# A change to a kernel

A Trainium2 kernel in Tile. Each change is traced through the code before it is run; then its result is given, and at the end why.

## The inputs

From the reference program:

~~~python
D_MODEL = 1024
BATCH = 1
SEQ = 2048
DEPTH = 1
MIX_WIDTH = D_MODEL
SB_WIDTH = D_MODEL // 2
SB_HEADS = 8
SB_HEAD_DIM = SB_WIDTH // SB_HEADS
POOL_WIDTH = MIX_WIDTH - SB_WIDTH
POOL_WINDOWS = (2, 4, 8, 16)
POOL_GROUPS = len(POOL_WINDOWS)
POOL_GROUP_DIM = POOL_WIDTH // POOL_GROUPS
IN_WIDTH = 3 * SB_WIDTH + POOL_WIDTH
D_FF = -(-8 * D_MODEL // (3 * 256)) * 256
Q_BLOCK = 128
N_MOD = 6
EPS = 1e-6
kernel_name = "hybrid_stickbreak_pool_block"
_drawn_inputs = setup_inputs
def setup_inputs(seed: int = 0) -> dict:
    key = jax.random.key(seed)
    ks = jax.random.split(key, 16)
    f32 = jnp.float32
    def nrm(k, shape, fan_in):
        return jax.random.normal(k, shape, f32) * fan_in ** -0.5
    def gain(k):
        return 1.0 + 0.05 * jax.random.normal(k, (DEPTH, D_MODEL), f32)
    return {
        "x": jax.random.normal(ks[0], (BATCH, SEQ, D_MODEL), f32),
        "c": jax.random.normal(ks[1], (BATCH, D_MODEL), f32),
        "w_cond": nrm(ks[2], (DEPTH, D_MODEL, N_MOD * D_MODEL), D_MODEL),
        "b_cond": 0.01 * jax.random.normal(ks[3], (DEPTH, N_MOD * D_MODEL), f32),
        "g_mix_pre": gain(ks[4]),
        "g_mix_post": gain(ks[5]),
        "w_in": nrm(ks[6], (DEPTH, D_MODEL, IN_WIDTH), D_MODEL),
        "w_pool": nrm(ks[7], (DEPTH, POOL_GROUPS, POOL_GROUP_DIM, POOL_GROUP_DIM), POOL_GROUP_DIM),
        "pool_scale": 1.0 + 0.1 * jax.random.normal(ks[8], (DEPTH, POOL_WIDTH), f32),
        "w_out": nrm(ks[9], (DEPTH, MIX_WIDTH, D_MODEL), MIX_WIDTH),
        "g_ffn_pre": gain(ks[10]),
        "g_ffn_post": gain(ks[11]),
        "w_gate": nrm(ks[12], (DEPTH, D_MODEL, D_FF), D_MODEL),
        "w_up": nrm(ks[13], (DEPTH, D_MODEL, D_FF), D_MODEL),
        "w_down": nrm(ks[14], (DEPTH, D_FF, D_MODEL), D_FF),
    }
def setup_inputs(seed=0):
    import zlib
    import numpy as np
    out = dict(_drawn_inputs(seed))
    spreads = {}
    factors = {'b_cond': 3.724}
    for name, (base, spread) in spreads.items():
        noise = np.random.default_rng([zlib.crc32(name.encode()), seed]).standard_normal(out[name].shape)
        drawn = base * np.exp(spread * noise) if base else spread * noise
        out[name] = __import__('jax').numpy.asarray(drawn.astype(out[name].dtype))
    for name, factor in factors.items():
        out[name] = (out[name] * factor).astype(out[name].dtype)
    return out
~~~

## The kernel

This version passes the check below. Parts that the changes do not touch are left out, as marked.

~~~python
from contextlib import ExitStack
import concourse.bass as bass
import concourse.tile as tile
from concourse import mybir
from concourse.masks import make_identity
from concourse._compat import with_exitstack
F32 = mybir.dt.float32
F32R = mybir.dt.float32r
AF = mybir.ActivationFunctionType
ALU = mybir.AluOpType
ET = mybir.EngineType
PSUM = bass.MemoryType.PSUM
DRAM = bass.MemoryType.DRAM
P = 128
S = 2048
D = 1024
KC = D // P
HEADS = 8
DH = 64
SBW = 512
NG = 4
DFF = 2816
NF = DFF // P
TB = 512
NTB = S // TB
NT = S // P
EPS = 1e-6
NEG = -1e30
YGAP = 3
LAG = 2
# ... lines 31 to 37 stand in the diff
    nc = tc.nc
    xf = x[0]
    of = out[0]
    w_cond, w_in, w_out = w_cond[0], w_in[0], w_out[0]
    w_gate, w_up, w_down = w_gate[0], w_up[0], w_down[0]
    w_pool = w_pool[0]
    def raw(ap):
        return ap.bitcast(F32)
    def split(hi, lo, src, low=nc.vector):
        nc.scalar.copy(hi, src)
        low.tensor_tensor(lo, src, raw(hi), ALU.subtract)
    def rows(w):
        return w.rearrange("(kc p) n -> p kc n", p=P)
    def mm3(ps, terms, first=True, last=True):
        n = len(terms)
        for i, ((lh, ll), (rh, rl)) in enumerate(terms):
            nc.tensor.matmul(ps, lh, rh, start=first and i == 0, stop=False)
            nc.tensor.matmul(ps, lh, rl, start=False, stop=False)
            nc.tensor.matmul(ps, ll, rh, start=False, stop=last and i == n - 1)
    def open_pool(stack, name, bufs=1, side=None):
        kw = {"side": side} if side else {}
        return stack.enter_context(tc.tile_pool(name=name, bufs=bufs, reuse_waits="tile", **kw))
    dram = ctx.enter_context(tc.tile_pool(name="dram", bufs=1, space=DRAM))
    const = ctx.enter_context(tc.tile_pool(name="const", bufs=1))
    def dt(name, shape):
        return dram.tile(shape, F32, tag=name, name=name)
    qd = [[dt(f"qd{i}_{tb}", [2, P, TB]) for tb in range(NTB)] for i in range(4)]
    kd = [[dt(f"kd{i}_{tb}", [2, P, TB]) for tb in range(NTB)] for i in range(4)]
    vd = [dt(f"vd{i}", [TB, HEADS, P]) for i in range(NTB)]
    mtd = [dt(f"mtd{i}", [KC, P, TB]) for i in range(NTB)]
# ... lines 68 to 73 stand in the diff
    ident = const.tile([P, P], F32, tag="ident", name="ident")
    make_identity(nc, ident)
    mhalf = const.tile([P, 1], F32, tag="mhalf", name="mhalf")
    nc.vector.memset(mhalf, -0.5)
    mods = {n: const.tile([P, KC], F32, tag=n, name=n) for n in ("am", "bm", "af", "bf")}
    fx = None
    def ft(tag, name, shape=(P, TB)):
        return fx.tile(list(shape), F32, tag=tag, bufs=FT[tag], name=name)
    def rstd_of(pool, ss, name):
        v = pool.tile([P, 1], F32, tag="rs_v", bufs=2, name=f"{name}_v")
        nc.vector.tensor_scalar(v, ss, 1.0 / D, EPS, ALU.mult, ALU.add)
        r = pool.tile([P, 1], F32, tag="rs_r", bufs=2, name=f"{name}_r")
        nc.gpsimd.tensor_tensor(r, v, mhalf, ALU.pow)
        return r
    def modulated_t(pool, new_ps, xs, a, b, name):
        for half in range(2):
            pt = new_ps(f"{name}_pt{half}")
            for j in range(4):
                kc = 4 * half + j
                nc.tensor.transpose(pt[:, j * P:(j + 1) * P], xs[:, kc * P:(kc + 1) * P], ident)
            h32 = ft("tr", f"{name}_h{half}", (P, 4, P)) if pool is fx else pool.tile([P, 4, P], F32, tag="h32", bufs=4, name=f"{name}_h{half}")
            for j in range(4):
                kc = 4 * half + j
                if half:
                    nc.scalar.activation(h32[:, j, :], pt[:, j * P:(j + 1) * P], AF.Identity,
                                         bias=b[:, kc:kc + 1], scale=a[:, kc:kc + 1])
                else:
                    nc.vector.tensor_scalar(h32[:, j, :], pt[:, j * P:(j + 1) * P],
                                            a[:, kc:kc + 1], b[:, kc:kc + 1], ALU.mult, ALU.add)
            yield slice(4 * half, 4 * half + 4), h32
    ph1 = ExitStack()
    order = ExitStack()
    order.enter_context(tc.manual_schedule(engines={ET.PE, ET.Activation, ET.DVE, ET.Pool}))
    psp = ph1.enter_context(tc.tile_pool(name="ps1", bufs=2, space=PSUM, reuse_waits="tile"))
    c1 = open_pool(ph1, "c1")
    wst = open_pool(ph1, "wst", bufs=2)
    up = open_pool(ph1, "up")
# ... lines 111 to 113 left out
    def mm_ps(name, alone=False):
        turn[0] += 1
        return z_ps(name) if turn[0] % 2 and not alone else psum("mm", 1, name)
# ... lines 117 to 133 left out
    cs = c1.tile([P, KC], F32, tag="cs", name="cs")
# ... lines 135 to 137 left out
    hts = ExitStack()
    ha = open_pool(hts, "ha", side="right")
    hb = open_pool(hts, "hb", side="right")
    pro = ExitStack()
    hc = open_pool(pro, "hc", side="right")
    tokp = open_pool(pro, "tok", bufs=2, side="right")
    condst = ExitStack()
    cond = open_pool(condst, "cond", bufs=2, side="right")
    ht = {}
    lows = []
    c_sb = cond.tile([P, KC], F32, tag="c", bufs=1, name="c_sb")
# ... lines 149 to 155 left out
    nc.vector.tensor_tensor(cs, cs, c_sb, ALU.mult)
# ... lines 157 to 160 left out
    def cond_step(acc, part, kc):
        wc = cond.tile([P, D], F32, tag="wc", bufs=4, name=f"wc{part}_{kc}")
        nc.sync.dma_start(wc, wc_rows[:, kc, part * D:(part + 1) * D])
        if kc == 0:
            nc.vector.tensor_scalar_mul(acc, wc, cs[:, 0:1])
        elif part > 1 and kc % 2:
            nc.scalar.mul(wc, wc, cs[:, kc:kc + 1])
            nc.gpsimd.tensor_tensor(acc, acc, wc, ALU.add)
        else:
            nc.vector.scalar_tensor_tensor(acc, wc, cs[:, kc:kc + 1], acc, ALU.mult, ALU.add)
    def new_acc(part):
        return cond.tile([P, D], F32, tag="acc", bufs=2, name=f"acc{part}")
    def column_part(acc, part, dst):
        ps = t_ps(f"cp{part}")
        for kc in range(KC):
            nc.tensor.matmul(ps[:, kc:kc + 1], acc[:, kc * P:(kc + 1) * P], ones[:, 0:1],
                             start=True, stop=True)
        nc.vector.tensor_tensor(dst, ps[:, 0:KC], colv[:, part * KC:(part + 1) * KC], ALU.add)
    def scale_part(acc, part, dst, g0):
        column_part(acc, part, dst)
        nc.vector.scalar_tensor_tensor(dst, dst, 1.0, colv[:, g0:g0 + KC], ALU.add, ALU.mult)
    def gate_part(acc, part, g_post, dst):
        g = cond.tile([1, D], F32, tag="grow", bufs=1, name=f"gr{part}")
        nc.sync.dma_start(g, g_post)
        b = cond.tile([1, D], F32, tag="brow", bufs=1, name=f"br{part}")
        nc.sync.dma_start(b, b_cond[:, part * D:(part + 1) * D])
        o = cond.tile([P, D], F32, tag="wc", bufs=4, name=f"go{part}")
        for half in range(2):
            cols = slice(half * TB, (half + 1) * TB)
            ps = z_ps(f"gp{part}_{half}")
            nc.tensor.matmul(ps, ones, acc[:, cols], start=True, stop=False)
            nc.tensor.matmul(ps, ones[0:1, :], b[0:1, cols], start=False, stop=True)
            pg = z_ps(f"gg{part}_{half}")
            nc.tensor.matmul(pg, ones[0:1, :], g[0:1, cols], start=True, stop=True)
            nc.scalar.copy(o[:, cols], ps)
            nc.vector.tensor_tensor(o[:, cols], o[:, cols], pg, ALU.mult)
        nc.sync.dma_start(dst, o)
    def rest_of_cond():
        for part in (2, 3, 4, 5):
            acc = new_acc(part)
            for kc in range(KC):
                yield lambda: cond_step(acc, part, kc)
            yield lambda: None
            if part == 2:
                yield lambda: gate_part(acc, part, g_mix_post, gmd)
            elif part == 3:
                yield lambda: column_part(acc, part, mods["bf"])
            elif part == 4:
                yield lambda: scale_part(acc, part, mods["af"], 56)
            else:
                yield lambda: gate_part(acc, part, g_ffn_post, gfd)
    def normed_rows(tb, j, xs=None):
        t0 = tb * TB + j * P
        xt = tokp.tile([P, D], F32, tag="xt", name=f"xt{tb}_{j}")
        nc.sync.dma_start(xt, xf[t0:t0 + P, :])
        if xs is None:
            xs = tokp.tile([P, D], F32, tag="xs", name=f"xs{tb}_{j}")
        ss = tokp.tile([P, 1], F32, tag="ss", name=f"ss{tb}_{j}")
        nc.scalar.activation(xs, xt, AF.Square, accum_out=ss)
# ... lines 220 to 226 left out
    def put_tokens(tb, j, xs):
        hi, lo = ht[tb]
        cols = slice(j * P, (j + 1) * P)
        for kcs, h32 in modulated_t(tokp, t_ps, xs, mods["am"], mods["bm"], f"x{tb}_{j}"):
            eng = nc.gpsimd if kcs.start == 0 else nc.vector
# ... lines 232 to 240 left out
    def token_ops(tb, into=None):
# ... lines 242 to 254 left out
    def pool_ops(tb, ps, g):
        win = 2 << g
        u = up.tile([P, 16 + TB], F32, tag="u", name=f"u{g}_{tb}")
        def take():
            nc.scalar.copy(u[:, 16:], ps)
            nc.gpsimd.tensor_copy(u[:, 0:16], halo[g])
            nc.gpsimd.tensor_copy(halo[g], u[:, TB:TB + 16])
        yield take
        prev, step, ahead, n = u, 1, 1, 0
        while step < win:
# ... lines 265 to 267 left out
            prev, step, ahead, n = cur, 2 * step, ahead + 2 * step, n + 1
# ... lines 269 to 276 left out
        mh = up.tile([P, TB], F32R, tag="umh", name=f"umh{g}_{tb}")
        ml = up.tile([P, TB], F32R, tag="uml", name=f"uml{g}_{tb}")
        yield lambda: split(mh, ml, m)
        def finish():
            py = t_ps(f"y{g}_{tb}")
            mm3(py, [(wp[g], (mh, ml))])
            y = up.tile([P, TB], F32, tag="um", name=f"uy{g}_{tb}")
            nc.vector.tensor_scalar_mul(y, py, colv[:, 64 + g:65 + g])
            nc.sync.dma_start(mtd[tb][4 + g], y)
        yield finish
    small, urgent, delayed = [], [], []
# ... lines 288 to 305 left out
    def chunk_load(chunk, th):
        kind, m = chunk
        nm = f"w{kind}{m}_{th}"
        w32 = wst.tile([P, KC, P], F32, tag="w32", name=f"{nm}_32")
        n0 = base[kind] + m * P
        nc.sync.dma_start(w32, rows(w_in)[:, :, n0:n0 + P])
        return (w32, wst.tile([P, KC, P], F32R, tag="wh", name=f"{nm}_h"),
                wst.tile([P, KC, P], F32R, tag="wl", name=f"{nm}_l"))
# ... lines 314 to 316 left out
    def pieces(th, chunks, tasks, loaded):
        loaded = dict(enumerate(loaded))
        for i, (n, tb) in enumerate(tasks):
            kind, m = chunks[n]
# ... lines 321 to 329 left out
            for k in range(KC):
# ... lines 331 to 334 left out
                if k == KC - 1:
                    if kind == "u":
                        ops = pool_ops(tb, ps, m)
# ... lines 338 to 345 left out
    def v_pieces(wvs, pool):
        for tb in range(NTB):
            hi, lo = ht[tb]
            for j in range(4):
                ps = mm_ps(f"v{tb}_{j}")
                cols = slice(j * P, (j + 1) * P)
# ... lines 352 to 366 left out
        for n, _ in enumerate(main):
# ... lines 368 to 370 left out
        for ops, _, _ in sides:
# ... lines 372 to 382 left out
    ready = [normed_rows(0, j, early[0][:, j, :]) for j in range(4)]
# ... lines 384 to 395 left out
        for _ in put_tokens(0, j, ready[j]):
            pass
    for g in range(NG):
        w32 = cond.tile([P, P], F32, tag="wp32", name=f"wp32_{g}")
# ... lines 400 to 406 left out
    def v_weight_ops():
# ... lines 408 to 411 left out
        for j in range(4):
            cols = slice(j * P, (j + 1) * P)
            w32 = pool.tile([P, KC, P], F32, tag="wv32", bufs=1, name=f"wv32_{j}")
# ... lines 415 to 428 left out
    def block_loads(h, tb):
# ... lines 430 to 435 left out
        for l in range(2):
            half = slice(l * DH, (l + 1) * DH)
# ... lines 438 to 443 left out
    def weights_step(u, i):
        h, tb, sc = u
# ... lines 446 to 458 left out
        scans.append((u, i, z, sg, L, nm))
    def scan_step(u, i, z, sg, L, nm):
# ... lines 461 to 466 left out
        nc.vector.tensor_tensor_scan(pr[:, 0:L][:, ::-1], z[:, 0:L][:, ::-1], sg[:, 0:L],
                                     pr[:, L:L + 1], ALU.mult, ALU.bypass)
        w = att.tile([P, TB], F32, tag="w", bufs=OFF + 4, name=f"w{nm}")
        nc.gpsimd.tensor_tensor(w[:, 0:L], sg[:, 0:L], pr[:, 1:L + 1], ALU.mult)
        prevs[i] = pr
        wss.setdefault(u, []).append(w)
    def turn_step(u, b):
        h, tb, sc = u
# ... lines 475 to 480 left out
        wh = att.tile([P, TB], F32R, tag="wth", bufs=4, name=f"wth{nm}")
        wl = att.tile([P, TB], F32R, tag="wtl", bufs=4, name=f"wtl{nm}")
        split(wh[:, lo0:], wl[:, lo0:], wt[:, lo0:])
        return wh, wl, lo0
    def values_step(u, b, wh, wl, lo0):
        h, tb, sc = u
        hp, j = h // 2, h % 2
        first = sc == tb and b == 0
        last = sc == 0 and b == 3
# ... lines 490 to 493 left out
        nc.tensor.matmul(av[:, lo0:], vb, wh[:, lo0:], start=first, stop=False)
        nc.tensor.matmul(av[:, lo0:], vb, wl[:, lo0:], start=False, stop=last)
        if last:
            o1 = att.tile([DH, TB], F32, tag="o1", bufs=1, name=f"o1_{h}_{tb}")
            nc.scalar.copy(o1, av[DH:P, :])
            nc.vector.tensor_tensor(o1, av[0:DH, :], o1, ALU.add)
            nc.sync.dma_start(mtd[tb][hp, j * DH:(j + 1) * DH, :], o1)
    def unit_loads(u):
        h, tb, sc = u
# ... lines 503 to 505 left out
    for hp in range(4):
        chunks += [("q", hp), ("k", hp)]
        chunks += [("u", g) for g in {1: (0, 1), 3: (2, 3)}.get(hp, ())]
    def fillers():
# ... lines 510 to 512 left out
        yield from pieces(1, chunks, tasks, [first])
        while small or urgent or delayed:
            run_small()
            yield
# ... lines 517 to 526 left out
    for _ in range(START):
        next(fill)
    taken = START
    attending = True
    steps = [(u, i) for u in units for i in range(4)]
    wo32 = []
    def wo_load():
        k = len(wo32)
        if k < KC:
            w32 = wst.tile([P, D], F32, tag="w32", name=f"wo32_{k}")
            nc.sync.dma_start(w32, w_out[k * P:(k + 1) * P, :])
            wo32.append(w32)
    def wo_piece():
        nonlocal wo_next
# ... lines 541 to 543 left out
        cols = slice(part * 256, (part + 1) * 256)
        split(wo[k][0][:, cols], wo[k][1][:, cols], wo32[k][:, cols], (nc.gpsimd, nc.vector)[part % 2])
        wo_next += 1
    waiting = []
    spent = 0.0
    for n in range(len(steps) + OFF):
        if n < len(steps):
            u, i = steps[n]
# ... lines 552 to 555 left out
        if len(scans) > 1 or n >= len(steps) and scans:
            scan_step(*scans.pop(0))
        if len(waiting) > LAG:
            values_step(*waiting.pop(0))
        if n >= OFF:
            u, b = steps[n - OFF]
            waiting.append((u, b, *turn_step(u, b)))
        goal = START + (N_PIECES - START) * spent / (4 * sum(area[:END]))
        while fill is not None and taken < goal:
            taken += 1
            if next(fill, 0) == 0:
                fill = None
        for pool, here in ((hb, not wo and taken >= HB_FREE), (ha, len(wo) == 4 and fill is None)):
            if here:
                hi, lo = (pool.tile([P, 4, D], F32R, tag=tag, name=f"wo_{pool.name}{tag}")
                          for tag in ("hi", "lo"))
                wo.extend((hi[:, k, :], lo[:, k, :]) for k in range(4))
                if pool is hb:
                    wo_load()
        if wo_next < 4 * len(wo):
            wo_piece()
    for a in waiting:
        values_step(*a)
    while wo_next < 4 * KC:
        wo_piece()
    order.close()
    ph1.close()
    psf = ctx.enter_context(tc.tile_pool(name="psf", bufs=8, space=PSUM, reuse_waits="tile"))
    f_ps = lambda name: psf.tile([P, TB], F32, tag="mm", name=name)
    ring = open_pool(ctx, "ring", bufs=RB)
    SBT = S // 2
# ... lines 587 to 595 stand in the diff
    EARLY = ("b11", "b21", "t2", "t3")
    LATE = ("t1", "t4", "b22")
    def put(ops, n, cols, src, low=nc.vector):
        split(ops[n][0][:, :, cols], ops[n][1][:, :, cols], src, low)
    h2st = ExitStack()
    ops = new_ops(open_pool(h2st, "ops0"), 0, EARLY)
    op2st = ExitStack()
    op0 = open_pool(op2st, "op0")
    op = open_pool(op2st, "op2", bufs=2)
    gm = op.tile([P, D], F32, tag="gm", bufs=1, name="gm")
# ... lines 606 to 615 stand in the diff
        pss = []
        for nh in range(2):
            ps = f_ps(f"mix{T}_{nh}")
            cs2 = slice(nh * TB, (nh + 1) * TB)
            mm3(ps, [((mh[:, k, :], ml[:, k, :]), (wo[k][0][:, cs2], wo[k][1][:, cs2])) for k in range(KC)])
            pss.append(ps)
        return xt, pss
    def after_mix(T, xt, pss):
        ss = op.tile([P, 2], F32, tag="ss", name=f"mss{T}")
        x1 = op.tile([P, D], F32, tag="x1", name=f"x1_{T}")
        halves = [slice(nh * TB, (nh + 1) * TB) for nh in range(2)]
        for nh in range(2):
            nc.scalar.activation(x1[:, halves[nh]], pss[nh], AF.Square, accum_out=ss[:, nh:nh + 1])
        nc.vector.tensor_tensor(ss[:, 0:1], ss[:, 0:1], ss[:, 1:2], ALU.add)
        r = rstd_of(op, ss[:, 0:1], f"mr{T}")
        for nh in range(2):
            nc.vector.scalar_tensor_tensor(x1[:, halves[nh]], pss[nh], r, gm[:, halves[nh]], ALU.mult, ALU.mult)
            nc.gpsimd.tensor_tensor(x1[:, halves[nh]], x1[:, halves[nh]], xt[:, halves[nh]], ALU.add)
        nc.sync.dma_start(x1d[T], x1)
        s2 = op.tile([P, 1], F32, tag="s2", name=f"s2_{T}")
        nc.scalar.activation(xt, x1, AF.Square, accum_out=s2)
        r2 = rstd_of(op, s2, f"fr{T}")
        xs = ft("gf", f"x1s{T}", (P, D)) if fx else xt
        nc.vector.tensor_scalar_mul(xs, x1, r2)
        return xs
    held_rows = {}
    def put_h2(T, xs, pool=None):
        i, second = T % NTS % HK, T % NTS >= HK
        cols = slice(i * P, (i + 1) * P)
        for kcs, h32 in modulated_t(pool or op, f_ps, xs, mods["af"], mods["bf"], f"f{T}"):
            nc.sync.dma_start(h2d[T][:, kcs, :], h32)
            if T >= NTS:
                continue
            low_k = kcs.start == 0
            if not second:
                put(ops, "b11" if low_k else "b21", cols, h32)
                if low_k:
                    held_rows["b11"] = h32
            elif low_k:
                held_rows["b12"] = h32
            else:
                t3, t2 = held_rows["b12"], held_rows["b11"]
                nc.vector.tensor_tensor(t3, h32, t3, ALU.subtract)
                put(ops, "t3", cols, t3)
                nc.vector.tensor_tensor(t2, t3, t2, ALU.add)
                put(ops, "t2", cols, t2)
    late = []
    sequence = [sb * NTS + half * HK + i for sb in range(2) for i in range(HK) for half in range(2)]
    for T in sequence:
        m = mix(T)
        if T == sequence[-1]:
            hts.close()
            fx = open_pool(ctx, "fx", side="right")
# ... lines 669 to 720 stand in the diff
            nc.vector.tensor_tensor(s, ps, rest, ALU.add)
            nc.scalar.activation(s, s, AF.Silu)
        def keep(n, s):
# ... lines 724 to 908 stand in the diff
def kernel(**inputs):
    import numpy as _np
    import concourse.bacc as _bacc
    from concourse.bass_utils import run_bass_kernel_spmd as _run
    nc = _bacc.Bacc("TRN2", target_bir_lowering=False, num_devices=1)
    arrays, args = {}, []
    for name in _INS:
        a = _np.ascontiguousarray(inputs[name])
        arrays[f"in_{name}_dram"] = a
        args.append(nc.dram_tensor(f"in_{name}_dram", a.shape, mybir.dt.from_np(a.dtype), kind="ExternalInput").ap())
    o = nc.dram_tensor("out_0_dram", _OUT[0], F32, kind="ExternalOutput").ap()
    with tile.TileContext(nc) as tc:
        block_kernel(tc, *args, o)
    r = _run(nc, [arrays], core_ids=[0])
    return r.results[0]["out_0_dram"]
~~~

## The check

Each version is built for the chip and then run in the instruction-level simulator with its race detector on. The run must end, and the outputs must be finite and agree with the reference within bounds. A version can fail by a data race, a semaphore race, a deadlock, NaN or inf, wrong values, a read of memory that it has not written, or a refusal by the build. The simulator fills memory that was never written with NaN and refuses most reads of bytes that still belong to an earlier tile. Tile gives a tile its slot at its first write; tiles of one tag take their slots in the order in which the code first writes them, while other ready work may be reordered; a deadlock over slots is found when the kernel is built.

## Change 1, to the kernel above

~~~diff
--- before.py
+++ after.py
@@ -31,7 +31,8 @@
 OFF = 7
 ZB, WB = 3, 2
 RB = 5
-FT = {"sr": 4, "p1": 1, "u2": 2, "u3": 2, "u4": 1, "cu": 2, "s": 7, "gs": 3, "tr": 4, "gf": 1}
+FT = {"sr": 4, "p1": 1, "u2": 2, "u3": 2, "u4": 1, "cu": 2, "s": 6, "gs": 3, "tr": 4, "gf": 1}
+LA, HELD = 2, 4
 @with_exitstack
 def block_kernel(ctx, tc, x, c, w_cond, b_cond, g_mix_pre, g_mix_post, w_in, w_pool,
                  pool_scale, w_out, g_ffn_pre, g_ffn_post, w_gate, w_up, w_down, out):
@@ -68,6 +69,7 @@
     x1d = [dt(f"x1d{i}", [P, D]) for i in range(NT)]
     h2d = [dt(f"h2d{i}", [P, KC, P]) for i in range(NT)]
     ga = [{n: dt(f"ga{sb}{n}", [P, NF // 2, TB]) for n in ("a11", "a12", "s1", "s2", "s3", "s4", "a22")} for sb in range(2)]
+    f0d = [dt(f"f0d{i}", [P, TB]) for i in range(4)]
     td = {n: dt(f"td{n}", [P, NF // 2, TB]) for n in ("t1", "t2", "t3", "t4")}
     gmd = dt("gmd", [P, D])
     gfd = dt("gfd", [P, D])
@@ -587,9 +589,13 @@
     NTS = SBT // P
     HK = KC // 2
     HF = NF // 2
+    used = [0]
+    used = [0]
+    used = [0]
     def operand(name):
-        return (ring.tile([P, TB], F32R, tag="wh", name=f"{name}_h"),
-                ring.tile([P, TB], F32R, tag="wl", name=f"{name}_l"))
+        used[0] += 1
+        pool = fx if fx is not None and used[0] % (RB + 1) == 0 else ring
+        return [pool.tile([P, TB], F32R, tag=f"w{n}", bufs=1 if pool is fx else RB, name=f"{name}_{n}") for n in "hl"]
     def new_ops(pool, sb, names):
         return {n: (pool.tile([P, HK, TB], F32R, tag=f"{n}h", bufs=1, name=f"{n}h{sb}"),
                     pool.tile([P, HK, TB], F32R, tag=f"{n}l", bufs=1, name=f"{n}l{sb}")) for n in names}
@@ -606,10 +612,10 @@
     nc.sync.dma_start(gm, gmd)
     def mix(T):
         tb, cols = T // 4, slice((T % 4) * P, (T % 4 + 1) * P)
+        mh = op.tile([P, KC, P], F32R, tag="mh", name=f"mh_{T}")
+        ml = op.tile([P, KC, P], F32R, tag="ml", name=f"ml_{T}")
         m32 = op0.tile([P, KC, P], F32, tag="m32", bufs=1, name=f"m32_{T}")
         nc.sync.dma_start(m32, mtd[tb][:, :, cols].rearrange("k p t -> p k t"))
-        mh = op.tile([P, KC, P], F32R, tag="mh", name=f"mh_{T}")
-        ml = op.tile([P, KC, P], F32R, tag="ml", name=f"ml_{T}")
         split(mh, ml, m32)
         xt = op.tile([P, D], F32, tag="xt", name=f"xr{T}")
         nc.sync.dma_start(xt, xf[T * P:(T + 1) * P, :])
@@ -669,52 +675,69 @@
         late.append((T, after_mix(T, *m)))
         if len(late) > 1:
             put_h2(*late.pop(0))
-    def load_pair(kind, src, j, name):
-        pool = ring if kind == "g" else fx
-        w32 = pool.tile([P, 2, KC, P], F32, tag="w32", bufs=1, name=f"{name}_32")
-        for i, f in enumerate((j, j + HF)):
-            nc.sync.dma_start(w32[:, i], rows(src)[:, :, f * P:(f + 1) * P])
-        return w32
-    def pair_weights(w32, name):
-        a11, a12, a21, a22 = (w32[:, i, k:k + HK, :].rearrange("p k n -> p (k n)") for i in (0, 1) for k in (0, HK))
-        def ready(n, src):
-            h, l = operand(f"{name}_{n}")
-            split(h, l, src)
-            return [w.rearrange("p (k n) -> p k n", k=HK) for w in (h, l)]
-        s3, s2, s4 = (ft("sr", f"{name}_{n}") for n in ("s3", "s2", "s4"))
-        yield ready("a11", a11)
-        yield ready("a12", a12)
-        nc.gpsimd.tensor_tensor(s3, a11, a21, ALU.subtract)
-        nc.gpsimd.tensor_tensor(a21, a21, a22, ALU.add)
-        nc.gpsimd.tensor_tensor(s2, a21, a11, ALU.subtract)
-        yield ready("s2", s2)
-        yield ready("s3", s3)
-        yield ready("s1", a21)
-        yield ready("a22", a22)
-        nc.gpsimd.tensor_tensor(s4, a12, s2, ALU.subtract)
-        yield ready("s4", s4)
-    def quarter(name, weights, n):
-        w, t, ps = next(weights), ops[n], f_ps(f"{n}_{name}")
-        mm3(ps, [((w[0][:, k, :], w[1][:, k, :]), (t[0][:, k, :], t[1][:, k, :])) for k in range(HK)])
-        return ps
-    def plus(tag, name, ps, rest):
-        t = ft(tag, f"{tag}{name}")
-        nc.vector.tensor_tensor(t, ps, rest, ALU.add)
-        return t
-    def matrix_early(name, weights, take):
-        ps = quarter(name, weights, "b11")
-        p1 = ft("p1", f"p1{name}")
-        nc.scalar.copy(p1, ps)
-        take(0, 0, quarter(name, weights, "b21"), p1)
-        u2 = plus("u2", name, quarter(name, weights, "t2"), p1)
-        return u2, plus("u3", name, quarter(name, weights, "t3"), u2)
-    def matrix_late(name, weights, take, u2, u3):
-        ps = quarter(name, weights, "t1")
-        take(1, 1, ps, u3)
-        u4 = plus("u4", name, ps, u2)
-        take(1, 0, quarter(name, weights, "t4"), u3)
-        take(0, 1, quarter(name, weights, "b22"), u4)
-    def gate_up(sb, j, between=None):
+    steps = []
+    class Step:
+        def __init__(self, split, mm, take=()):
+            self.split, self.mm, self.take, self.ahead = split, mm, list(take), []
+    def quarters(w32):
+        return [w32[:, i, k:k + HK, :].rearrange("p k n -> p (k n)") for i in (0, 1) for k in (0, HK)]
+    def matrix(kind, src, sb, j, take):
+        name = f"{kind}{sb}_{j}"
+        st = {}
+        def load():
+            pool = ring if kind == "g" else fx
+            st["w32"] = w32 = pool.tile([P, 2, KC, P], F32, tag="w32", bufs=1, name=f"{name}_32")
+            for i, f in enumerate((j, j + HF)):
+                nc.sync.dma_start(w32[:, i], rows(src)[:, :, f * P:(f + 1) * P])
+            st["a11"], st["a12"], st["s1"], st["a22"] = quarters(w32)
+        def s3():
+            st["s3"] = ft("sr", f"{name}_s3")
+            nc.gpsimd.tensor_tensor(st["s3"], st["a11"], st["s1"], ALU.subtract)
+        def s1():
+            nc.gpsimd.tensor_tensor(st["s1"], st["s1"], st["a22"], ALU.add)
+        def s2():
+            st["s2"] = ft("sr", f"{name}_s2")
+            nc.gpsimd.tensor_tensor(st["s2"], st["s1"], st["a11"], ALU.subtract)
+        def s4():
+            st["s4"] = ft("sr", f"{name}_s4")
+            nc.gpsimd.tensor_tensor(st["s4"], st["a12"], st["s2"], ALU.subtract)
+        def plus(tag, ps, rest):
+            t = ft(tag, f"{tag}{name}")
+            nc.vector.tensor_tensor(t, ps, rest, ALU.add)
+            return t
+        def take_p1(ps):
+            st["p1"] = ft("p1", f"p1{name}")
+            nc.scalar.copy(st["p1"], ps)
+        def take_p6(ps):
+            st["u2"] = plus("u2", ps, st["p1"])
+        def take_p7(ps):
+            st["u3"] = plus("u3", ps, st["u2"])
+        def take_p5(ps):
+            take(1, 1, ps, st["u3"])
+            st["u4"] = plus("u4", ps, st["u2"])
+        def step(w, t, after):
+            def split_w():
+                h, l = operand(f"{name}_{w}")
+                split(h, l, st[w])
+                st[w + "r"] = [x.rearrange("p (k n) -> p k n", k=HK) for x in (h, l)]
+            def mm():
+                st["ps"] = ps = f_ps(f"{t}_{name}")
+                (wh, wl), (th, tl) = st[w + "r"], ops[t]
+                mm3(ps, [((wh[:, k, :], wl[:, k, :]), (th[:, k, :], tl[:, k, :])) for k in range(HK)])
+                return ps
+            s = Step(split_w, mm)
+            s.take = [lambda: after(s.ps)]
+            return s
+        r = [step("a11", "b11", take_p1),
+             step("a12", "b21", lambda ps: take(0, 0, ps, st["p1"])),
+             step("s2", "t2", take_p6),
+             step("s3", "t3", take_p7),
+             step("s1", "t1", take_p5),
+             step("a22", "t4", lambda ps: take(1, 0, ps, st["u3"])),
+             step("s4", "b22", lambda ps: take(0, 1, ps, st["u4"]))]
+        r[0].ahead = [(5, load), (3, s3), (3, s1), (2, s2), (0, s4)]
+        return r
+    def gate_up(sb, j):
         ss = {}
         def take_gate(i, tb, ps, rest):
             s = ss[i, tb] = ft("s", f"s{sb}_{j}_{i}{tb}")
@@ -724,185 +747,280 @@
             nc.sync.dma_start(ga[sb][n][:, j, :], s)
         def take_up(i, tb, ps, rest):
             s = ss[i, tb]
-            u = plus("cu", f"{sb}_{j}_{i}{tb}", ps, rest)
+            u = ft("cu", f"cu{sb}_{j}_{i}{tb}")
+            nc.vector.tensor_tensor(u, ps, rest, ALU.add)
             nc.gpsimd.tensor_tensor(s, s, u, ALU.mult)
-            if (i, tb) in ((0, 0), (1, 1)):
-                keep("a11" if i == 0 else "a22", s)
-            elif (i, tb) == (1, 0):
-                keep("a12", s)
-            else:
-                a11, a12, a22 = ss[0, 0], ss[1, 0], ss[1, 1]
-                s3, s2, s4 = (ft("gs", f"g{n}{sb}_{j}") for n in ("s3", "s2", "s4"))
-                nc.gpsimd.tensor_tensor(s3, a11, s, ALU.subtract)
-                nc.gpsimd.tensor_tensor(s, s, a22, ALU.add)
-                nc.gpsimd.tensor_tensor(s2, s, a11, ALU.subtract)
-                nc.gpsimd.tensor_tensor(s4, a12, s2, ALU.subtract)
-                for n, t in (("s3", s3), ("s1", s), ("s2", s2), ("s4", s4)):
-                    keep(n, t)
-        both = []
-        for src, kind, take in ((w_gate, "g", take_gate), (w_up, "u", take_up)):
-            name = f"{kind}{sb}_{j}"
-            weights = pair_weights(load_pair(kind, src, j, name), name)
-            state = matrix_early(name, weights, take)
-            both.append((name, weights, take, *state))
-            if between is None:
-                matrix_late(*both[-1])
-        if between is not None:
-            between()
-            for b in both:
-                matrix_late(*b)
-    def down_sums(j):
-        b11, b12, b21, b22 = (ft("tr", f"wd{n}_{j}") for n in ("11", "12", "21", "22"))
-        for t, f, n0 in ((b11, j, 0), (b12, j, TB), (b21, j + HF, 0), (b22, j + HF, TB)):
-            nc.sync.dma_start(t, w_down[f * P:(f + 1) * P, n0:n0 + TB])
-        sums(nc.gpsimd, b11, b12, b21, b22)
-        for n, t in (("t2", b11), ("t3", b12), ("t4", b21), ("t1", b22)):
-            nc.sync.dma_start(td[n][:, j, :], t)
-    def sums(eng, b11, b12, b21, b22, done=lambda n, t: None):
-        done("b11", b11)
-        done("b21", b21)
-        done("b22", b22)
+            if (i, tb) != (0, 1):
+                keep({(0, 0): "a11", (1, 1): "a22", (1, 0): "a12"}[i, tb], s)
+                return
+            a11, a12, a22 = ss[0, 0], ss[1, 0], ss[1, 1]
+            s3, s2, s4 = (ft("gs", f"g{n}{sb}_{j}") for n in ("s3", "s2", "s4"))
+            nc.gpsimd.tensor_tensor(s3, a11, s, ALU.subtract)
+            keep("s3", s3)
+            nc.gpsimd.tensor_tensor(s, s, a22, ALU.add)
+            keep("s1", s)
+            nc.gpsimd.tensor_tensor(s2, s, a11, ALU.subtract)
+            keep("s2", s2)
+            nc.gpsimd.tensor_tensor(s4, a12, s2, ALU.subtract)
+            keep("s4", s4)
+        g, u = matrix("g", w_gate, sb, j, take_gate), matrix("u", w_up, sb, j, take_up)
+        r = g[:4] + u[:4] + g[4:] + u[4:] if sb == j == 0 else g + u
+        if sb == 0 and j > 0:
+            for i, at in [(j - 1, 10 if j < HF - 1 else 2)] + [(j, 10)] * (j == HF - 1):
+                for n, op in zip((8, 5, 4, 2, 0), down_sums(i)):
+                    r[at].ahead.append((n, op))
+        return r
+    def combine(eng, b11, b12, b21, b22):
         for n, t, x, y, op in (("t3", b12, b22, b12, ALU.subtract), ("t2", b11, b12, b11, ALU.add),
                                ("t1", b22, b22, b11, ALU.subtract), ("t4", b21, b21, b11, ALU.subtract)):
             eng.tensor_tensor(t, x, y, op)
-            done(n, t)
-    def token_operands(tag, sb, i, names):
-        raws = []
-        for half in range(2):
-            for k in range(2):
-                t = ft(tag, f"hs{sb}_{i}_{half}{k}", (P, HK, P))
-                nc.sync.dma_start(t, h2d[sb * NTS + half * HK + i][:, k * HK:(k + 1) * HK, :])
-                raws.append(t)
-        b11, b21, b12, b22 = raws
-        cols = slice(i * P, (i + 1) * P)
-        sums(nc.vector, b11, b12, b21, b22, lambda n, t: put(ops, n, cols, t) if n in names else None)
-    def down(sb, dn, between):
-        gf = ft("gf", f"gf{sb}", (P, D))
-        nc.sync.dma_start(gf, gfd)
-        ss = dn.tile([P, NTS, 2], F32, tag="fss", bufs=1, name=f"fss{sb}")
-        slots = ["u2", "u2", "u3", "u3", "cu", "cu", "s", "s"] + ["s"] * 5 + ["gs"] * 3
-        v, c22, c11, u = ([ft(slots.pop(0), f"y{sb}_{n}{i}") for i in range(HK)] for n in ("v", "c22", "c11", "u"))
+            yield n, t
+    def down_sums(j):
+        st = []
+        def load():
+            for i, n0 in ((j, 0), (j, TB), (j + HF, 0), (j + HF, TB)):
+                st.append(ft("tr", f"wd{i}_{n0}"))
+                nc.sync.dma_start(st[-1], w_down[i * P:(i + 1) * P, n0:n0 + TB])
+            st.append(combine(nc.gpsimd, *st))
+        def one():
+            n, t = next(st[4])
+            nc.sync.dma_start(td[n][:, j, :], t)
+        return [load] + [one] * 4
+    def raw_tokens(tags, sb, i):
+        r = []
+        for n, tag in enumerate(tags):
+            t = ft(tag, f"hs{sb}_{i}_{n}", (P, HK, P))
+            half, k = n % 2, n // 2 * HK
+            nc.sync.dma_start(t, h2d[sb * NTS + half * HK + i][:, k:k + HK, :])
+            r.append(t)
+        return r
+    def late_operands():
+        sets = [["tr"] * 4, ["gs"] * 3 + ["u4"]]
+        put_h2(*late.pop(0), fx)
+        ops.update(new_ops(open_pool(h2st, "ops0b"), 0, LATE))
+        raw = [raw_tokens(sets[i], 0, i) for i in range(2)]
+        yield
+        for i in range(HK):
+            cols = slice(i * P, (i + 1) * P)
+            b11, b12, b21, b22 = raw[i]
+            eng = (nc.vector, nc.gpsimd)[i % 2]
+            eng.tensor_tensor(b12, b12, b11, ALU.subtract)
+            eng.tensor_tensor(b11, b22, b12, ALU.subtract)
+            eng.tensor_tensor(b21, b21, b11, ALU.subtract)
+            yield
+            put(ops, "t1", cols, b12)
+            yield
+            put(ops, "t4", cols, b21)
+            put(ops, "b22", cols, b22)
+            if i < 2:
+                raw.append(raw_tokens(sets[i], 0, i + 2))
+            yield
+    def token_operands():
+        raw = raw_tokens(["sr"] * 4, 1, 0)
+        yield
+        for i in range(HK):
+            cols = slice(i * P, (i + 1) * P)
+            b11, b12, b21, b22 = raw
+            for n, t in (("b11", b11), ("b21", b21), ("b22", b22)):
+                put(ops, n, cols, t)
+                yield
+            done = []
+            for n, t in combine(nc.gpsimd, *raw):
+                done.append((n, t))
+                yield
+                put(ops, *((n, cols, t)))
+            if i + 1 < HK:
+                raw = raw_tokens(["sr"] * 4, 1, i + 1)
+                yield
+    def down(sb, dn):
+        st = {}
+        slots = ["u2", "u2", "u3", "u3", "cu", "cu"] + ["s"] * 6
         wd_rows = w_down.rearrange("(i j p) n -> i p j n", p=P, i=2)
-        QF = 4
-        def phase(n, a, b, held=0):
-            if b[0] == "b":
-                i, n0 = (b[1] == "2"), (b[2] == "2") * TB
-                src = wd_rows[i][:, :, n0:n0 + TB]
-            else:
-                src = td[b]
-            pss = [f_ps(f"dn{sb}{n}_{i}") for i in range(HK)]
-            kept = []
-            for j in range(HF):
-                if j % QF == 0:
-                    m = min(QF, HF - j)
-                    g32 = (ring, fx)[j // QF % 2].tile([P, QF, TB], F32, tag="w32", bufs=1, name=f"g{sb}{n}_{j}")
-                    nc.sync.dma_start(g32[:, 0:m], ga[sb][a][:, j:j + m, :])
-                w32 = ft("tr", f"w{sb}{n}_{j}")
-                nc.sync.dma_start(w32, src[:, j, :])
-                pairs = []
-                for kind, s in (("g", g32[:, j % QF, :]), ("w", w32)):
-                    name = f"{kind}{sb}{n}_{j}"
-                    if j >= HF - held:
-                        pair = [dn.tile([P, TB], F32R, tag=f"{kind}k{l}", bufs=held, name=f"{name}{l}") for l in "hl"]
-                    else:
-                        pair = operand(name)
-                    split(*pair, s)
-                    pairs.append(pair)
-                if j >= HF - held:
-                    kept.append((j, *pairs))
-                    continue
-                for i in range(HK):
-                    add_block(pss[i], i, j, *pairs)
-            return pss, kept
+        quads = []
+        def start():
+            st["gf"] = gf = ft("gf", f"gf{sb}", (P, D))
+            nc.sync.dma_start(gf, gfd)
+            st["ss"] = dn().tile([P, NTS, 2], F32, tag="fss", bufs=1, name=f"fss{sb}")
+            for n in ("v", "c22", "u"):
+                st[n] = [ft(slots.pop(0), f"y{sb}_{n}{i}") for i in range(HK)]
         def add_block(ps, i, j, g, w):
             cols = slice(i * P, (i + 1) * P)
             mm3(ps, [((g[0][:, cols], g[1][:, cols]), w)], first=j == 0, last=j == HF - 1)
+        def phase(n, a, b, take, held=0):
+            if b[0] == "b":
+                src = wd_rows[b[1] == "2"][:, :, (b[2] == "2") * TB:][:, :, 0:TB]
+            else:
+                src = td[b]
+            ph = {}
+            QF = 3 if n == "p1" else 4
+            def chunk(j):
+                name = f"{sb}{n}_{j}"
+                def load_g():
+                    m = min(QF, HF - j)
+                    t = (ring, fx)[len(quads) % 2].tile([P, 4, TB], F32, tag="w32", bufs=1, name=f"g{name}")
+                    quads.append(t)
+                    ph["gq", j // QF] = t
+                    nc.sync.dma_start(t[:, 0:m], ga[sb][a][:, j:j + m, :])
+                def load_w():
+                    ph["w", j] = t = ft("tr", f"w{name}")
+                    nc.sync.dma_start(t, src[:, j, :])
+                def split_gw():
+                    pairs = []
+                    for kind, s in (("g", ph["gq", j // QF][:, j % QF, :]), ("w", ph["w", j])):
+                        if j >= HF - held:
+                            pair = [dn().tile([P, TB], F32R, tag=f"{kind}k{l}", bufs=held, name=f"{kind}{name}{l}") for l in "hl"]
+                        else:
+                            pair = operand(f"{kind}{name}")
+                        split(*pair, s)
+                        pairs.append(pair)
+                    ph[j] = pairs
+                def mm():
+                    if j == 0:
+                        ph["ps"] = [f_ps(f"dn{sb}{n}_{i}") for i in range(HK)]
+                    for i in range(HK):
+                        add_block(ph["ps"][i], i, j, *ph[j])
+                s = Step(split_gw, mm)
+                if j % QF == 0:
+                    s.ahead.append((5, load_g))
+                s.ahead.append((4, load_w))
+                if j == HF - 1:
+                    s.take = [lambda i=i: take(i, ph["ps"][i]) for i in range(HK)]
+                if held and j >= HF - held:
+                    s.mm = lambda: None
+                    s.take = []
+                return s
+            r = [chunk(j) for j in range(HF)]
+            if held:
+                def tail(i):
+                    def mm():
+                        for j in range(HF - held, HF):
+                            add_block(ph["ps"][i], i, j, *ph[j])
+                    return Step(lambda: None, mm, [lambda: take(i, ph["ps"][i])])
+                r += [tail(i) for i in range(HK)]
+            return r
         def add(t, ps, rest):
             nc.vector.tensor_tensor(t, ps, rest, ALU.add)
-        def squares(t, row, half, junk):
-            nc.scalar.activation(junk, t, AF.Square, accum_out=ss[:, row, half:half + 1])
-        def gated(t, half, eng):
-            eng.tensor_tensor(t, t, gf[:, half * TB:(half + 1) * TB], ALU.mult)
+        def half_done(t, row, half, junk, eng=nc.gpsimd):
+            nc.scalar.activation(junk, t, AF.Square, accum_out=st["ss"][:, row, half:half + 1])
+            eng.tensor_tensor(t, t, st["gf"][:, half * TB:(half + 1) * TB], ALU.mult)
+        def row_tile(tag, kind, row):
+            if not sb:
+                return ft(tag, f"{kind}{sb}_{row}{tag}")
+            return dn().tile([P, TB], F32, tag=f"{kind}{tag}", bufs=HK, name=f"{kind}{sb}_{row}{tag}")
         def fetch(row):
-            x1 = []
-            for half, tag in enumerate(("p1", "u4")):
-                t = ft(tag, f"x1b{sb}_{row}{half}") if sb == 0 else dn.tile([P, TB], F32, tag=f"x1{half}", bufs=4, name=f"x1b{row}{half}")
+            st["x1", row] = [row_tile(tag, "x1b", row) for tag in ("p1", "u4")]
+            for half, t in enumerate(st["x1", row]):
                 nc.sync.dma_start(t, x1d[sb * NTS + row][:, half * TB:(half + 1) * TB])
-                x1.append(t)
-            return x1
-        def norm(row):
-            r = ss[:, row, 0:1]
-            nc.vector.tensor_tensor(r, r, ss[:, row, 1:2], ALU.add)
+            if not sb and row < HK:
+                st["c11", row] = c = ft("gs", f"c{row}")
+                nc.sync.dma_start(c, f0d[row])
+        def finish(row, c):
+            r = st["ss"][:, row, 0:1]
+            T = sb * NTS + row
+            x1 = st["x1", row]
+            nc.vector.tensor_tensor(r, r, st["ss"][:, row, 1:2], ALU.add)
             nc.vector.tensor_scalar(r, r, 1.0 / D, EPS, ALU.mult, ALU.add)
             nc.gpsimd.tensor_tensor(r, r, mhalf, ALU.pow)
-        def finish(row, c, x1):
-            r = ss[:, row, 0:1]
-            T = sb * NTS + row
             for half in (1, 0):
                 nc.vector.scalar_tensor_tensor(c[half], c[half], r, x1[half], ALU.mult, ALU.add)
                 nc.sync.dma_start(of[T * P:(T + 1) * P, half * TB:(half + 1) * TB], c[half])
-        pss, _ = phase("p1", "a11", "b11")
-        for i in range(HK):
-            nc.scalar.copy(u[i], pss[i])
-        between(0)
-        pss, _ = phase("p2", "a12", "b21")
-        for i in range(HK):
-            add(c11[i], pss[i], u[i])
-            squares(c11[i], i, 0, pss[i])
-            gated(c11[i], 0, nc.gpsimd)
-        between(1)
-        pss, _ = phase("p6", "s2", "t2")
-        for i in range(HK):
-            add(u[i], pss[i], u[i])
-        between(2)
-        pss, _ = phase("p7", "s3", "t3")
-        for i in range(HK):
-            add(v[i], pss[i], u[i])
-        between(3)
-        pss, _ = phase("p5", "s1", "t1")
-        for i in range(HK):
-            add(c22[i], pss[i], v[i])
-            add(u[i], pss[i], u[i])
-            squares(c22[i], HK + i, 1, pss[i])
-            gated(c22[i], 1, nc.gpsimd)
-        pss, _ = phase("p4", "a22", "t4")
-        for i in range(HK):
-            x1 = fetch(HK + i)
-            add(v[i], pss[i], v[i])
-            squares(v[i], HK + i, 0, pss[i])
-            gated(v[i], 0, nc.gpsimd)
-            norm(HK + i)
-            finish(HK + i, (v[i], c22[i]), x1)
-        pss, kept = phase("p3", "s4", "b22", 4 if sb else 0)
-        x1s = [fetch(i) for i in range(HK)] if sb else None
-        with tc.manual_schedule(engines={ET.Activation, ET.DVE, ET.Pool}) if sb else ExitStack():
-            for i in range(HK):
-                for j, g, w in kept:
-                    add_block(pss[i], i, j, g, w)
-                x1 = x1s[i] if sb else fetch(i)
-                add(u[i], pss[i], u[i])
-                squares(u[i], i, 1, pss[i])
-                gated(u[i], 1, nc.vector if sb else nc.gpsimd)
-                norm(i)
-                finish(i, (c11[i], u[i]), x1)
-    def last_rows():
-        put_h2(*late.pop(0), fx)
-        ops.update(new_ops(open_pool(h2st, "ops0b"), 0, LATE))
-        for i in range(HK):
-            token_operands("tr", 0, i, LATE)
+        def take_p1(i, ps):
+            nc.scalar.copy(st["u"][i], ps)
+        def take_p2(i, ps):
+            c = st["c11", i] = row_tile("gs", "c", i)
+            add(c, ps, st["u"][i])
+            half_done(c, i, 0, ps)
+            if not sb:
+                nc.sync.dma_start(f0d[i], c)
+        def take_p6(i, ps):
+            add(st["u"][i], ps, st["u"][i])
+        def take_p7(i, ps):
+            add(st["v"][i], ps, st["u"][i])
+        def take_p5(i, ps):
+            add(st["c22"][i], ps, st["v"][i])
+            add(st["u"][i], ps, st["u"][i])
+            half_done(st["c22"][i], HK + i, 1, ps)
+            if sb or i == 0:
+                fetch(HK + i)
+        def take_p4(i, ps):
+            v = st["v"][i]
+            add(v, ps, v)
+            half_done(v, HK + i, 0, ps)
+            finish(HK + i, (v, st["c22"][i]))
+            if not sb:
+                fetch((HK + i + 1) % NTS)
+            elif i == HK - 1:
+                for row in range(HK):
+                    fetch(row)
+        def take_p3(i, ps):
+            u = st["u"][i]
+            add(u, ps, u)
+            half_done(u, i, 1, ps, nc.vector if sb else nc.gpsimd)
+            finish(i, (st["c11", i], u))
+            if not sb and i + 1 < HK:
+                fetch(i + 1)
+        r = []
+        for n, a, b, take in (("p1", "a11", "b11", take_p1), ("p2", "a12", "b21", take_p2), ("p6", "s2", "t2", take_p6),
+                              ("p7", "s3", "t3", take_p7), ("p5", "s1", "t1", take_p5), ("p4", "a22", "t4", take_p4),
+                              ("p3", "s4", "b22", take_p3)):
+            r += phase(n, a, b, take, HELD if sb and n == "p3" else 0)
+        r[0].ahead.append((0, start))
+        return r
     op2st.close()
-    for sb in range(2):
-        for j in range(HF):
-            gate_up(sb, j, last_rows if sb == j == 0 else None)
+    order2 = ExitStack()
+    order2.enter_context(tc.manual_schedule(engines={ET.PE, ET.Activation, ET.DVE, ET.Pool}))
+    dnst = ExitStack()
+    pools = {}
+    def halves():
+        def switch():
+            nonlocal ops, h2st
+            h2st.close()
+            h2st = ExitStack()
+            ops = new_ops(open_pool(h2st, "ops1"), 1, EARLY + LATE)
+        def last():
+            h2st.close()
+            pools[1] = open_pool(dnst, "dn1")
+        small = open_pool(ctx, "dn0", side="right")
+        pools[0] = small
+        r = []
+        for sb in range(2):
+            for j in range(HF):
+                r += gate_up(sb, j)
+            d = down(sb, lambda sb=sb: pools[sb])
+            d[0].ahead.insert(0, (0, last if sb else switch))
             if sb == 0:
-                down_sums(j)
-        h2st.close()
-        h2st = ExitStack()
-        with ExitStack() as dst:
-            if sb == 0:
-                ops = new_ops(open_pool(h2st, "ops1"), 1, EARLY + LATE)
-            dn = open_pool(dst, f"dn{sb}")
-            down(sb, dn, (lambda i: token_operands("sr", 1, i, EARLY + LATE)) if sb == 0 else lambda i: None)
+                ops1_at = len(r) + 1
+            r += d
+        return r, ops1_at
+    steps, ops1_at = halves()
+    sides = {4: late_operands, ops1_at: token_operands}
+    ahead = {}
+    for n, s in enumerate(steps):
+        for k, op in s.ahead:
+            ahead.setdefault(max(n - k, -1), []).append(op)
+    takes, side = [], None
+    for op in ahead.pop(-1, []):
+        op()
+    for n in range(LA):
+        steps[n].split()
+    for n, s in enumerate(steps):
+        for op in ahead.get(n, []):
+            op()
+        s.ps = s.mm()
+        for _ in range(2 if len(takes) > 4 else 1):
+            if takes:
+                takes.pop(0)()
+        if n + LA < len(steps):
+            steps[n + LA].split()
+        if n in sides:
+            side = sides[n]()
+        if side is not None and next(side, 0) == 0:
+            side = None
+        takes += s.take
+    for t in takes:
+        t()
+    order2.close()
+    dnst.close()
 _INS = ["x", "c", "w_cond", "b_cond", "g_mix_pre", "g_mix_post", "w_in", "w_pool", "pool_scale",
         "w_out", "g_ffn_pre", "g_ffn_post", "w_gate", "w_up", "w_down"]
 _OUT = ((1, S, D), "float32")
~~~

### Trace

1. The diff, hunk by hunk.
 - Constants: `FT["s"]` goes 7 to 6; `LA, HELD = 2, 4` are added. `u4` and `p1` keep one slot each, `tr` four, `gs` three, `sr` four.
 - DRAM: four tiles `f0d`, [128, 512], are added.
 - `operand`: every sixth pair comes from `fx` (bufs=1), the others from `ring` (bufs=RB=5). `used = [0]` is written three times.
 - `mix`: the `mh` and `ml` tile() calls move above `m32`.
 - Gate/up: generators become `Step` objects with `split`, `mm`, `take` and `ahead`. `take_up` stores each Strassen sum as it is made.
 - `late_operands` and `token_operands` become side generators, advanced once per step.
 - `down`: becomes steps with `load_g`, `load_w`, `split_gw` and tails. First-half `c11` rows go through `gs` and `f0d`.
 - The driver runs under `manual_schedule` over PE, Activation, DVE and Pool.

2. `FT`: the `s` tag. One `gate_up` makes four `s` tiles, and six slots leave two for the next j. In `down`, `slots` lists six entries for `v`, `c22`, `u` as `u2,u2,u3,u3,cu,cu` plus six `s`, twelve tiles in all. Six `s` tiles in six slots agree.

3. `used` written three times is one list in the end, and no call comes between the lines. `mix`: a slot is given at first write, and `split(mh, ml, m32)` still follows the DMA into `m32`. The moved tile() calls alter nothing.

4. `operand`: call 6 takes `fx`, call 12 takes `fx` again. With `LA = 2`, step n's mm is issued before the split of step n+2, so about three gate pairs are live against six slots. A down chunk makes two pairs, hence at most six live; the split of n+2 comes after mm(n), whose pairs are then released by PE. No cycle here.

5. Names in `matrix`: the first gate load has key `max(0-5, -1) = -1`; `s3`, `s1`, `s2` have key -1 and `s4` key 0. `load` precedes them in the list and sets `st["a11"]` and the rest before use. The up matrix starts at index 4, so its load also has key -1, its `s3` and `s1` key 1, its `s2` key 2 and its `s4` key 4.

6. Tag `sr`, four slots: gate `s3`, `s2`, `s4`, up `s3` fill it by n=1. Up `s2` on Pool at n=2 needs a release: gate `s2` is split at n=0 and gate `s3` at n=1, both before it. Up `s4` at n=4 finds the other slot freed. This closes on the line `steps[n + LA].split()`.

7. Order of the first fourteen steps: `r = g[:4] + u[:4] + g[4:] + u[4:] if sb == j == 0`. So indices 0–3 are gate b11, b21, t2, t3; 4–7 the same for up; 8, 9, 10 are gate t1, t4, b22; 11–13 those for up. `ops` holds `EARLY = ("b11", "b21", "t2", "t3")` before the side runs.

8. Side generator, by hand. `sides = {4: late_operands, ...}` and one `next(side, 0)` per step; a bare `yield` gives None, which is not 0.
 - n=4: `put_h2`, `new_ops`, `raw` for i=0 and i=1, first yield.
 - n=5: sums of i=0. n=6: `put(ops, "t1", cols, b12)` for columns 0–127. n=7: t4 and b22 for i=0, raw i=2 loaded.
 - n=8: sums of i=1 on Pool. n=9: t1 for i=1. n=10: t4 and b22 for i=1, then raw i=3.
 - n=11–13: i=2. n=14–16: i=3.

9. Are the late operands complete when used? Step 8's `mm` is emitted before that trip's `next(side, 0)`, and reads `th[:, k, :]`, all 512 columns of `t1`. Only columns 0–127 have been written, at n=6. Columns 128–511 arrive at n=9, 12 and 15. Steps 9 and 10 read t4 and b22 with at most one or two of four column blocks in place. The removed code ran all four `token_operands` calls in `between()` before any `matrix_late`. The new ranges are read unwritten. This is a fault that would appear when the kernel runs.

10. Do the raw tiles of the side share slots safely with the step's own tiles? The sets are `[["tr"] * 4, ["gs"] * 3 + ["u4"]]`. So at n=4 the fourth tile of raw i=1, `b22`, is DMA-written into the single `u4` slot. Its readers are the Pool subtraction at n=8 and `put(ops, "b22", cols, b22)` at n=10. That put is `nc.scalar.copy` then `low.tensor_tensor(...)` with low=nc.vector.

11. Who else writes `u4`? `take_p5` does: `st["u4"] = plus("u4", ps, st["u2"])`, a DVE `tensor_tensor` into `ft("u4", ...)`. Step 8 is gate `s1`/`t1`, with `after` = `take_p5`. `takes += s.take` appends it at the end of trip 8, and the list holds one entry per trip, since each trip pops one and adds one. It is popped at n=9, before that trip's side advance.

12. Can a backlog delay that pop beyond n=10? Gate and up steps each carry exactly one take, and trips 0–8 each add one; trips 1–8 each pop one. The list is length one at trip 9, so the pop is of step 8's take. No delay exists.

13. The cycle then: the DVE write of gate `u4`, at n=9, needs the only `u4` slot. The slot is held by raw i=1's `b22` until the DVE subtraction of n=10 has read it. DVE is among the engines of `order2.enter_context(tc.manual_schedule(...))`, so its instructions stay in written order, and n=10's subtraction stands behind n=9's addition. The addition waits for the subtraction, and the subtraction sits behind the addition. The ScalarE/VectorE queues are strict FIFO, as the Trainium skill states in "PSUM — Partial Sum Buffer", so nothing on the chip would jump it either. The slot order cannot be swapped: raw i=1's tile is first written in code order before gate `u4`.

14. Other tags at this place. `gs`: three raw tiles from n=4, reused by raw i=3 at n=10; `take_up`'s sums come only after step 13, following their last reads or not, which the cycle already precedes. `tr`: `put_h2` takes two, raw i=0 four; the first two go out by DMA to `h2d`, which no manual order holds. `p1`: gate's copy is last read by `take_p6` at n=3, before up's at n=5.

15. `f0d` is written in `take_p2` and read in `fetch` for rows under `HK`, at `take_p4` or `take_p3`, later in the code. That tile dependency is tracked. Space totals for SBUF cannot be formed from the printed lines.

16. Weighing. Two faults were found. The partly unwritten `t1`, `t4` and `b22` operands would be met by the simulator. The `u4` slot cycle is certain on every schedule, since both instructions are on manually ordered DVE, and slot deadlocks are found while building, before any simulation. Each late operand tile has had some write before its matmul, so nothing printed suggests an earlier refusal. The forecast is a deadlock over the `u4` slot at build.

Verdict before the run: it deadlocks (chance of passing: 3 in 100).

### Result

The version deadlocked.

~~~text
DeadlockException: Deadlock detected!
Tile u0_1_32_13239 (needed by I-13240, InstDMACopy from kernel.py::691) is waiting for a slot of tag 'w32' of pool 'fx' (bufs=1); all of that tag's slots are held by u0_0_32_12786.
Tile gf1_21995 (needed by I-21996, InstDMACopy from kernel.py::842) is waiting for a slot of tag 'gf' of pool 'fx' (bufs=1); all of that tag's slots are held by gf0_16518.
Tile u4g0_0_13064 (needed by I-13065, InstTensorTensor from kernel.py::706) is waiting for a slot of tag 'u4' of pool 'fx' (bufs=1); all of that tag's slots are held by hs0_1_3_12945.
Tile hs0_3_1_13098 (needed by I-13099, InstDMACopy from kernel.py::794) is waiting for a slot of tag 'gs' of pool 'fx' (bufs=3); all of that tag's slots are held by hs0_1_1_12941, hs0_1_2_12943, hs0_3_0_13096.
Tile wd0_0_13242 (needed by I-13243, InstDMACopy from kernel.py::783) is waiting for a slot of tag 'tr' of pool 'fx' (bufs=4); all of that tag's slots are held by hs0_2_0_13015, hs0_2_1_13017, hs0_2_2_13019, hs0_2_3_13021.
Tile g0_2_32_13406 (needed by I-13407, InstDMACopy from kernel.py::691) is waiting for a slot of tag 'w32' of pool 'ring' (bufs=1); all of that tag's slots are held by g0_1_32_13045.
If the tiles on a line above must be live at the same time, raise bufs= for their tag or give some of them another tag.
  line 1038, in kernel: with tile.TileContext(nc) as tc:
~~~

## Trying a fix

Step 13 found this cycle: `u4g0_0_13064` waits for the one `u4` slot, held by `hs0_1_3_12945`. Step 9 found its companion. A repair must finish `late_operands` by trip 7, before `take_p5` and the matmul on `t1`; pacing the driver does both.

~~~diff
--- before.py
+++ after.py
@@ -1015,6 +1015,7 @@
         if n in sides:
             side = sides[n]()
-        if side is not None and next(side, 0) == 0:
-            side = None
+        for _ in range(4 if n < 8 else 1):
+            if side is not None and next(side, 0) == 0:
+                side = None
         takes += s.take
     for t in takes:
~~~

Thirteen advances are needed to pass every yield: trips 4, 5 and 6 give twelve, and trip 7 writes the last `t4` and `b22` columns. The `u4` tile of set 3 is then read before trip 9, and step 8 reads complete operands. Raw reloads follow the reads of their slots in code. The remaining risk is a later slot cycle in `down`; recounting its tags shows none. Chance of passing: 75 in 100.

The patched version passed the check.

The run confirms that the build and the check pass with both faults mended together; the patched version was not run on a chip. The patch cures the fault and keeps the `u4` loan. It gives up one advance per trip on trips 4 to 7; fewer yields in `late_operands` should also serve by the same count, but that was not run.

In the forecast, "Thirteen advances are needed to pass every yield" is off by one: thirteen reach the last yield, and a fourteenth passes it. In the cause, "must finish `late_operands` by trip 7" is too strict: `t1` is due by trip 7, `t4` and `b22` by trip 8.

## Why change 1 failed

The rule comes from the code: under a fixed engine order, no read of the tile that holds the only slot may stand behind the next tile's first write into that slot, on one engine or through a chain of waits. The same holds for operands, which have to be complete before the matmul that reads them. Before the change, `last_rows` made all four `token_operands` calls with tag `tr` before any `matrix_late`, and borrowed no `u4` slot.

On a chip. The build stops while the instructions are being ordered, so no program exists and nothing reaches a chip.

The trace in hindsight. The forecast was right. Steps 10 to 13 decided it, and they hold: the borrowed `u4` slot, the take popped at n=9 and the reader at n=10, both on ordered DVE.

Step 9 is loose in one count: "at most one or two of four column blocks" is exactly one. Block 0 of `t4` and `b22` is put at n=7, and block 1 only at n=10, after that trip's matmul.

The second fault, of step 9, was never run alone, since the build stopped first. By the code it was real, and the patched version does not have it: all four blocks are put by n=7. The other closures, such as `sr`, `p1` and `f0d`, are not contradicted.

To carry over. When a side task advances one trip per step under a fixed engine order and borrows slots that the main steps also use, tabulate the trip of each loan's last read against the trip of the owner's next write into that slot, on the same engine and through any chain of waits between engines. In the same table, check that every column block is written, in code order, before the matmul that reads it.
